# A change to a kernel

A Trainium2 kernel in Tile. Each change is traced through the code before it is run; then its result is given, and at the end why.

## The inputs

From the reference program:

~~~python
D_MODEL = 1024
BATCH = 1
SEQ = 512
DEPTH = 4
DEC_BATCH = 8
DEC_SEQ = 4
PAST_LEN = 4096
PAGE_SIZE = 128
N_MIXERS = 4
N_POOL_L = (DEPTH + 3) // 4
N_CONV_L = (DEPTH + 2) // 4
N_GM_L = (DEPTH + 1) // 4
N_SC_L = DEPTH // 4
POOL_WINDOWS = (2, 4, 8, 16)
N_POOL_GROUPS = len(POOL_WINDOWS)
POOL_GROUP = D_MODEL // N_POOL_GROUPS
POOL_BUF = max(POOL_WINDOWS) - 1
CONV_WIDTH = 31
D_CONV = D_MODEL
CONV_BUF = CONV_WIDTH - 1
CHUNK = 128
D_GM = D_MODEL
N_GM_GROUPS = 4
GM_GROUP = D_GM // N_GM_GROUPS
SC_WIDTH = 3
SC_BUF = SC_WIDTH - 1
D_FF = -(-8 * D_MODEL // (3 * 256)) * 256
EPS = 1e-6
kernel_name = 'hybrid_pool_conv_gmlp_shortconv_decode_step'
_drawn_inputs = setup_inputs
def setup_inputs(seed: int = 0) -> dict:
    key = jax.random.key(seed)
    ks = iter(jax.random.split(key, 40))
    f32 = jnp.float32
    def nrm(shape, scale):
        return jax.random.normal(next(ks), shape, f32) * scale
    def gain(shape):
        return 1.0 + nrm(shape, 0.1)
    D = D_MODEL
    return {
        'x_prompt': nrm((BATCH, SEQ, D), 1.0),
        'x_sample': nrm((DEC_BATCH, DEC_SEQ, D), 1.0),
        'state_pool': nrm((N_POOL_L, DEC_BATCH, POOL_BUF, D), 1.0),
        'state_conv': nrm((N_CONV_L, DEC_BATCH, CONV_BUF, D_CONV), 0.5),
        'state_shortconv': nrm((N_SC_L, DEC_BATCH, SC_BUF, D), 1.0),
        'norm_mix': gain((DEPTH, D)),
        'norm_ffn': gain((DEPTH, D)),
        'norm_final': gain((D,)),
        'pool_w': nrm((N_POOL_L, N_POOL_GROUPS, POOL_GROUP, POOL_GROUP), POOL_GROUP ** -0.5),
        'pool_scale': gain((N_POOL_L, D)),
        'conv_w_in': nrm((N_CONV_L, D, 2 * D_CONV), D ** -0.5),
        'conv_b_in': nrm((N_CONV_L, 2 * D_CONV), 0.02),
        'conv_dw': nrm((N_CONV_L, CONV_WIDTH, D_CONV), CONV_WIDTH ** -0.5),
        'conv_dw_b': nrm((N_CONV_L, D_CONV), 0.02),
        'conv_ln_g': gain((N_CONV_L, D_CONV)),
        'conv_ln_b': nrm((N_CONV_L, D_CONV), 0.02),
        'conv_w_out': nrm((N_CONV_L, D_CONV, D), D_CONV ** -0.5),
        'gm_w_in': nrm((N_GM_L, D, 2 * D_GM), D ** -0.5),
        'gm_ln_g': gain((N_GM_L, D_GM)),
        'gm_ln_b': nrm((N_GM_L, D_GM), 0.02),
        'gm_w_s': nrm((N_GM_L, N_GM_GROUPS, CHUNK, CHUNK), CHUNK ** -0.5),
        'gm_b_s': gain((N_GM_L, N_GM_GROUPS, CHUNK)),
        'gm_w_out': nrm((N_GM_L, D_GM, D), D_GM ** -0.5),
        'sc_w_in': nrm((N_SC_L, D, 3 * D), D ** -0.5),
        'sc_conv': nrm((N_SC_L, SC_WIDTH, D), SC_WIDTH ** -0.5),
        'sc_w_out': nrm((N_SC_L, D, D), D ** -0.5),
        'ffn_w_in': nrm((DEPTH, D, 2 * D_FF), D ** -0.5),
        'ffn_w_out': nrm((DEPTH, D_FF, D), D_FF ** -0.5),
    }
def setup_inputs(seed=0):
    import zlib
    import numpy as np
    out = dict(_drawn_inputs(seed))
    spreads = {}
    factors = {'conv_b_in': 2.752, 'conv_ln_b': 4.567, 'gm_ln_b': 2.86}
    for name, (base, spread) in spreads.items():
        noise = np.random.default_rng([zlib.crc32(name.encode()), seed]).standard_normal(out[name].shape)
        drawn = base * np.exp(spread * noise) if base else spread * noise
        out[name] = __import__('jax').numpy.asarray(drawn.astype(out[name].dtype))
    for name, factor in factors.items():
        out[name] = (out[name] * factor).astype(out[name].dtype)
    return out
~~~

## The kernel

This version passes the check below.

~~~python
from contextlib import ExitStack
import concourse.bass as bass
import concourse.tile as tile
from concourse import mybir
from concourse._compat import with_exitstack
from concourse.masks import make_identity
F32 = mybir.dt.float32
F32R = mybir.dt.float32r
I32 = mybir.dt.int32
AF = mybir.ActivationFunctionType
ALU = mybir.AluOpType
PSUM = bass.MemoryType.PSUM
P = 128
D = 1024
NC = D // P
SEQ = 512
DB, DS = 8, 4
NS = DB * DS
DFF = 2816
NF = DFF // P
HF = NF // 2
DEPTH = 4
EPS = 1e-6
WIN = (2, 4, 8, 16)
PB, CB, SB = 15, 30, 2
CW, SW = 31, 3
CH = 128
NG = 4
HP = SEQ // 2
HW = (HP, HP + NS)
HO = (0, HP)
NT = SEQ + NS
TW = HP + NS
C_MIX = 0
C_FFN = C_MIX + DEPTH * NC
C_FIN = C_FFN + DEPTH * NC
C_PSC = C_FIN + NC
C_CB = C_PSC + NC
C_DW = C_CB + 2 * NC
C_DWB = C_DW + CW * NC
C_LNG = C_DWB + NC
C_LNB = C_LNG + NC
C_SC = C_LNB + NC
N_COL = C_SC + SW * NC
PM = {
    "first": (0, P, P), "same": (512, P, P), "new": (1024, NS, NS),
    "state": (1152, NS, DB * PB), "prev": (1280, 16, P),
}
PM_COLS = 1536
@with_exitstack
def trunk_kernel(
    ctx: ExitStack,
    tc: tile.TileContext,
    xA, xB, xt, xs, g0, pmc, par, st_pool, st_conv, st_sc,
    w_pool, w_cin, w_cout, w_gin, w_gout, w_sin, w_sout, w_fin, w_fout,
    gm_g, gm_b, wsT, wsS, gm_bs,
    o_y, o_pp, o_ps, o_psn, o_cp, o_cs, o_vp, o_vs, o_sp, o_ss,
):
    nc = tc.nc
    A, B = 0, 1
    cp = ctx.enter_context(tc.tile_pool(name="cp", bufs=1))
    ap = ctx.enter_context(tc.tile_pool(name="ap", bufs=NBUF))
    wp = ctx.enter_context(tc.tile_pool(name="wp", bufs=WBUF))
    sp = ctx.enter_context(tc.tile_pool(name="sp", bufs=1))
    pp = ctx.enter_context(tc.tile_pool(name="pp", bufs=8, space=PSUM))
    ctx.enter_context(tc.manual_schedule())
    dve, act, pool = nc.vector, nc.scalar, nc.gpsimd
    def T(name, dt=F32):
        return ap.tile([P, TW], dt, tag="A", name=name)
    def PS(name):
        return pp.tile([P, 512], F32, tag="ps", name=name)
    def b3(v, n=DB):
        return v.rearrange("p (b l) -> p b l", b=n)
    x = [cp.tile([P, NC, HW[h]], F32, tag=f"x{h}", name=f"x{h}") for h in (A, B)]
    colsT = cp.tile([P, N_COL], F32, tag="par", name="colsT")
    cpre = cp.tile([P, NC, CB], F32, tag="cpre", name="cpre")
    ones = cp.tile([P, P], F32, tag="ones", name="ones")
    dve.memset(ones, 1.0)
    def col(i):
        return colsT[:, i : i + 1]
    class Step:
        def __init__(self, loads, mm, evac, flush=False, fill=0.0):
            self.loads, self.mm, self.evac = loads, mm, evac
            self.flush, self.fill = flush, fill
    class Load:
        def __init__(self, src, n, name, share=0):
            self.src, self.n, self.name, self.share = src, n, name, share
            self.raw = self.hi = self.lo = None
        def dma(self):
            self.raw = wp.tile([P, 1024], F32, tag="raw", name=f"raw_{self.name}")[:, : self.n]
            nc.sync.dma_start(self.raw, self.src)
        def split(self):
            n, k = self.n, self.n - self.share
            raw = self.raw
            self.hi = wp.tile([P, 1024], F32R, tag="hi", name=f"hi_{self.name}")[:, :n]
            act.copy(self.hi, raw)
            self.lo = wp.tile([P, 1024], F32R, tag="lo", name=f"lo_{self.name}")[:, :n]
            dve.tensor_sub(self.lo[:, :k], raw[:, :k], self.hi[:, :k].bitcast(F32))
            if self.share:
                pool.tensor_sub(self.lo[:, k:], raw[:, k:], self.hi[:, k:].bitcast(F32))
        def tiles(self):
            for k in range(self.n // P):
                s = slice(k * P, (k + 1) * P)
                yield self.hi[:, s], self.lo[:, s]
    class Stream:
        def __init__(self):
            self.steps, self.loads = [], []
            self.nd = self.ns = 0
            self.pending, self.jobs, self.credit = [], [], 0.0
        def add(self, loads, mm, evac, flush=False, fill=0.0):
            for l in loads:
                if l not in self.loads[-6:]:
                    self.loads.append(l)
            self.steps.append(Step(loads, mm, evac, flush, fill))
        def do(self, fn):
            self.steps.append(fn)
        def job(self, gen):
            self.jobs.append(gen)
        def background(self, budget):
            self.credit = min(self.credit + budget, 2 * budget)
            while self.jobs and self.credit > 0:
                try:
                    v = next(self.jobs[0])
                except StopIteration:
                    self.jobs.pop(0)
                    continue
                if v is None:
                    return
                self.credit -= v
        def drain(self):
            while self.jobs:
                for _ in self.jobs.pop(0):
                    pass
        def advance(self):
            self.pending = [g for g in self.pending if next(g, self) is not self]
        def run(self):
            cur = -1
            for st in self.steps:
                if not isinstance(st, Step):
                    st()
                    continue
                for l in st.loads:
                    cur = max(cur, self.loads.index(l))
                while self.nd < min(cur + 1 + AHEAD, len(self.loads)):
                    self.loads[self.nd].dma()
                    self.nd += 1
                while self.ns < min(cur + 1 + AHEAD, len(self.loads)):
                    self.loads[self.ns].split()
                    self.ns += 1
                while self.nd < min(cur + 1 + AHEAD + WBUF, len(self.loads)):
                    self.loads[self.nd].dma()
                    self.nd += 1
                if st.flush:
                    while self.pending:
                        self.advance()
                ps = st.mm([t for l in st.loads for t in l.tiles()])
                self.advance()
                self.pending.append(st.evac(ps))
                self.background(st.fill)
            while self.pending:
                self.advance()
    S = Stream()
    def mm(wt, acts, halves, name):
        ps = {h: PS(f"ps_{name}_{h}") for h in halves}
        last = len(wt) - 1
        for k, (hi, lo) in enumerate(wt):
            for i, (w, part) in enumerate(((hi, 0), (hi, 1), (lo, 0))):
                for h in halves:
                    nc.tensor.matmul(
                        ps[h][:, : HW[h]],
                        w,
                        acts[h][k][part][:, : HW[h]],
                        start=(k == 0 and i == 0),
                        stop=(k == last and i == 2),
                    )
        return ps
    def rsqrt_(ms, shape_of, mk):
        wi, t = mk("ri"), mk("rt")
        wv, tv = shape_of(wi), shape_of(t)
        dve.tensor_scalar(wv.bitcast(I32), ms.bitcast(I32), 1, None, op0=ALU.logical_shift_right)
        dve.tensor_scalar(wv.bitcast(I32), wv.bitcast(I32), -1, -575186465, op0=ALU.mult, op1=ALU.add)
        for k in (64.0, 16.0, 4.0):
            dve.scalar_tensor_tensor(tv, wv, k, wv, op0=ALU.mult, op1=ALU.mult)
            dve.tensor_mul(tv, tv, ms)
            dve.scalar_tensor_tensor(wv, tv, -3.0, wv, op0=ALU.add, op1=ALU.mult)
        return wi
    def col_rsqrt(acc, h, name):
        w = HW[h]
        ps = PS(f"st_{name}")
        nc.tensor.matmul(ps[:, :w], ones, acc[:, :w], start=True, stop=True)
        ms = T(f"ms_{name}")
        dve.tensor_scalar(ms[:, :w], ps[:, :w], 1.0 / D, EPS, op0=ALU.mult, op1=ALU.add)
        return rsqrt_(ms[:, :w], lambda t: t[:, :w], lambda n: T(f"{n}_{name}"))
    class Norm:
        def __init__(self, gcol, name):
            self.g, self.name = gcol, name
            self.acc = [None, None]
            self.hs = [[None] * NC, [None] * NC]
            self.r = [None, None]
            self.sq = {}
        def square(self, h, c):
            w = HW[h]
            q = self.sq[h, c] = T(f"sq_{self.name}_{h}_{c}")
            act.activation(q[:, :w], x[h][:, c, :], AF.Square)
        def add_square(self, h, c, eng):
            w = HW[h]
            q = self.sq.pop((h, c))
            if c == 0:
                self.acc[h] = q
            else:
                eng.tensor_add(self.acc[h][:, :w], self.acc[h][:, :w], q[:, :w])
        def hi(self, h, c):
            t = T(f"hH_{self.name}_{h}_{c}", F32R)
            act.activation(t[:, : HW[h]], x[h][:, c, :], AF.Identity, scale=col(self.g + c))
            self.hs[h][c] = (t, None)
        def lo(self, h, c):
            w = HW[h]
            hi = self.hs[h][c][0]
            t = T(f"hL_{self.name}_{h}_{c}", F32R)
            dve.scalar_tensor_tensor(
                t[:, :w], x[h][:, c, :], col(self.g + c), hi[:, :w].bitcast(F32),
                op0=ALU.mult, op1=ALU.subtract,
            )
            self.hs[h][c] = (hi, t)
        def finish(self, h):
            if self.r[h] is None:
                self.r[h] = col_rsqrt(self.acc[h], h, f"{self.name}_{h}")
    def feed(n, hcs, eng):
        for h, c in hcs:
            n.hi(h, c)
        for h, c in hcs:
            n.square(h, c)
        yield
        for h, c in hcs:
            n.lo(h, c)
        for h, c in hcs:
            n.add_square(h, c, eng)
    def split(src, w, name):
        hi = T(f"H_{name}", F32R)
        lo = T(f"L_{name}", F32R)
        act.copy(hi[:, :w], src)
        return hi, lo
    def split_lo(parts, src, w, eng):
        hi, lo = parts
        eng.tensor_sub(lo[:, :w], src, hi[:, :w].bitcast(F32))
    def add_x(ps, h, c):
        w = HW[h]
        dve.tensor_add(x[h][:, c, :], ps[:, :w], x[h][:, c, :])
    def cols_of(src, name, share):
        return [Load(src[:, i], 1024, f"{name}_{i}", share) for i in range(2)]
    def ffn(layer, n, nxt, halves=(0, 1), rel=False, fill=(0.0, 0.0), tail=0):
        eng = pool if rel else dve
        hn = "".join(map(str, halves))
        for pi, (j0, j1) in enumerate(((0, HF), (HF, NF))):
            K = j1 - j0
            acts = [[None] * K, [None] * K]
            sil = {}
            def gate_evac(ps, j):
                for h in halves:
                    n.finish(h)
                for h in halves:
                    w = HW[h]
                    t = sil[j, h] = T(f"t_{layer}_{j}_{h}")
                    dve.tensor_mul(t[:, :w], ps[h][:, :w], n.r[h][:, :w])
                    act.activation(t[:, :w], t[:, :w], AF.Silu)
                yield
            def up_evac(ps, j, acts, j0):
                q = {}
                for h in halves:
                    w = HW[h]
                    q[h] = T(f"q_{layer}_{j}_{h}")
                    dve.tensor_mul(q[h][:, :w], ps[h][:, :w], n.r[h][:, :w])
                for h in halves:
                    w = HW[h]
                    t = sil.pop((j, h))
                    eng.tensor_mul(q[h][:, :w], q[h][:, :w], t[:, :w])
                    acts[h][j - j0] = split(q[h][:, :w], w, f"p_{layer}_{j}_{h}")
                yield
                for h in halves:
                    w = HW[h]
                    split_lo(acts[h][j - j0], q[h][:, :w], w, eng)
            for j in range(j0, j1):
                lg, lu = cols_of(w_fin[layer, j], f"fi{layer}_{j}_{hn}", 320 if rel else 0)
                S.add([lg], lambda wt, j=j: mm(wt, n.hs, halves, f"g{layer}_{j}"),
                      lambda ps, j=j: gate_evac(ps, j), flush=(j == j0), fill=fill[0])
                S.add([lu], lambda wt, j=j: mm(wt, n.hs, halves, f"u{layer}_{j}"),
                      lambda ps, j=j, acts=acts, j0=j0: up_evac(ps, j, acts, j0), fill=fill[0])
            def out_evac(ps, m, hs, last):
                for h in hs:
                    add_x(ps[h], h, m)
                if last and layer + 1 < DEPTH:
                    yield from feed(nxt, [(h, m) for h in hs], eng)
                elif last:
                    for h in hs:
                        nxt.square(h, m)
                    yield
                    for h in hs:
                        nxt.add_square(h, m, eng)
                yield
            ks = (j0 + (K + 1) // 2, j1)
            lds = []
            for m in range(NC):
                src = w_fout[layer, m]
                nm = f"fo{layer}_{pi}_{m}_{hn}"
                lds.append([
                    Load(src[:, a * P : b * P], (b - a) * P, f"{nm}_{a}", 192 if rel else 0)
                    for a, b in ((j0, ks[0]), ks)
                ])
            seq = [(m, halves) for m in range(NC)]
            if pi == 1 and tail:
                seq = [(m, halves) for m in range(NC - tail)]
                seq += [(m, (h,)) for h in halves for m in range(NC - tail, NC)]
            for i, (m, hs) in enumerate(seq):
                S.add(lds[m],
                      lambda wt, m=m, hs=hs, acts=acts: mm(wt, acts, hs, f"o{layer}_{pi}_{m}"),
                      lambda ps, m=m, hs=hs, last=(pi == 1): out_evac(ps, m, hs, last),
                      flush=(i == 0), fill=fill[1])
    def out_proj(src, acts, n, name, halves=(0, 1), rel=False, fill=0.0, between=None):
        hn = "".join(map(str, halves))
        eng = pool if rel else dve
        def evac(ps, m):
            for h in halves:
                add_x(ps[h], h, m)
            yield from feed(n, [(h, m) for h in halves], eng)
        for q in range(NC // 2):
            for i, l in enumerate(cols_of(src[q], f"{name}_{q}_{hn}", 320 if rel else 0)):
                m = 2 * q + i
                S.add([l], lambda wt, m=m: mm(wt, acts, halves, f"{name}_{m}"),
                      lambda ps, m=m: evac(ps, m), flush=(m == 0), fill=fill)
                if between:
                    between(m)
    blocks = [(A, 0, P), (A, P, P), (B, 0, P), (B, P, P), (B, HP, NS)]
    consts = cp.tile([P, PM_COLS], F32, tag="consts", name="pm")
    def pm(g, kind):
        o, n, _ = PM[kind]
        return consts[:, o + g * n : o + (g + 1) * n]
    def q4(t):
        return [t[:, 256 * g : 256 * (g + 1)] for g in range(NG)]
    ht = []
    t = wp.tile([P, 1024], F32, tag="hi", name="ht_0")
    nc.sync.dma_start(t, xt[0])
    ht.append(q4(t))
    ht.append([T(f"ht_1_{g}") for g in range(NG)])
    for g in range(NG):
        act.dma_start(ht[1][g][:, :256], q4(xt[1])[g])
    gBt = wp.tile([P, 1024], F32, tag="lo", name="gB")
    nc.sync.dma_start(gBt, g0.partition_broadcast(P)[:, 0, :])
    gB = q4(gBt)
    act.dma_start(consts, pmc)
    wpool = [Load(w_pool[:, i], 1024, f"pool{i}") for i in range(2)]
    for l in wpool:
        l.dma()
    nc.sync.dma_start(x[A], xA)
    act.dma_start(colsT, par)
    for b in (2, 3):
        ht.append([T(f"ht_{b}_{g}") for g in range(NG)])
        for g in range(NG):
            act.dma_start(ht[b][g][:, :256], q4(xt[b])[g])
    ht.append([T(f"ht_4_{g}") for g in range(NG)])
    stt = [T(f"stp_{g}") for g in range(NG)]
    for g in range(NG):
        pool.dma_start(ht[4][g][:NS, :256], q4(xs)[g])
        pool.dma_start(stt[g][: DB * PB, :256], q4(st_pool)[g])
    nf0 = Norm(C_FFN, "f0")
    def pool_half(h):
        w = HW[h]
        bl = [b for b in range(5) if blocks[b][0] == h]
        nb = len(bl)
        mv = sp.tile([P, nb, 2], F32, tag=f"pmv{h}", name=f"pmv{h}")
        dve.memset(mv, 1.0)
        for i, b in enumerate(bl):
            n = blocks[b][2]
            st = sp.tile([P, NG, 6], F32, tag=f"pst{b}", name=f"pst{b}")
            for g in range(NG):
                dve.bn_stats(out=st[:n, g, :], in_=ht[b][g][:n, :256])
            dve.bn_aggr(out=mv[:n, i, :], in_=st[:n])
            yield 1.4
        ms = sp.tile([P, nb], F32, tag=f"pms{h}", name=f"pms{h}")
        dve.tensor_mul(ms, mv[:, :, 0], mv[:, :, 0])
        dve.scalar_tensor_tensor(ms, ms, EPS, mv[:, :, 1], op0=ALU.add, op1=ALU.add)
        rs = rsqrt_(ms, lambda t: t, lambda n: sp.tile([P, nb], F32, tag=f"p{n}{h}", name=f"p{n}{h}"))
        yield 2.5
        for g in range(NG):
            for i, b in enumerate(bl):
                n = blocks[b][2]
                v = ht[b][g][:n, :256]
                dve.scalar_tensor_tensor(
                    v, v, rs[:n, i : i + 1], gB[g][:n, :256], op0=ALU.mult, op1=ALU.mult
                )
                gs = slice(256 * g, 256 * (g + 1))
                if b == 3:
                    nc.sync.dma_start(o_pp[:, gs], v[P - PB :])
                if b == 4:
                    nc.sync.dma_start(o_psn[:, gs], v)
            yield 1.0
        dact = [None] * NC
        def means(c):
            g = c // 2
            pd = PS(f"pd_{h}_{c}")
            mms = []
            for b in bl:
                _, o, n = blocks[b]
                if n == P:
                    mms.append((ht[b], P, o, P, pm(g, "first" if b == 0 else "same"), True))
                    if b > 0:
                        mms.append((ht[b - 1], P, o, 16, pm(g, "prev"), False))
                else:
                    mms.append((ht[b], NS, o, NS, pm(g, "new")[:NS], True))
                    mms.append((stt, DB * PB, o, NS, pm(g, "state")[: DB * PB], False))
            for i, (t, k, o, n, rhs, start) in enumerate(mms):
                nc.tensor.matmul(
                    pd[:, o : o + n], t[g][:k, (c % 2) * P : (c % 2 + 1) * P], rhs,
                    start=start, stop=(i + 1 == len(mms) or mms[i + 1][5]),
                )
            return pd
        def dsplit(c, pd):
            dact[c] = split(pd[:, :w], w, f"d_{h}_{c}")
            split_lo(dact[c], pd[:, :w], w, dve)
        def project(c):
            g = c // 2
            src = wpool[g // 2]
            wt = []
            for k in range(2):
                s = slice((g % 2) * 512 + k * 256 + (c % 2) * P, (g % 2) * 512 + k * 256 + (c % 2 + 1) * P)
                wt.append((src.hi[:, s], src.lo[:, s]))
            return mm(wt, {h: dact[2 * g : 2 * g + 2]}, (h,), f"pw_{c}")[h]
        def residual(c, ps):
            dve.scalar_tensor_tensor(
                x[h][:, c, :], ps[:, :w], col(C_PSC + c), x[h][:, c, :], op0=ALU.mult, op1=ALU.add
            )
            return feed(nf0, [(h, c)], pool)
        pend = []
        for c in range(0, NC, 2):
            pds = [means(c), means(c + 1)]
            yield None
            for i in range(2):
                dsplit(c + i, pds[i])
                yield 0.5
        if h == A:
            for l in wpool:
                l.split()
        prev = None
        for c in range(0, NC, 2):
            pss = [project(c), project(c + 1)]
            yield None
            fs = [residual(c, pss[0]), residual(c + 1, pss[1])]
            for f in fs:
                next(f)
            yield 0.8
            for f in fs:
                next(f, None)
            yield 0.8
    S.do(lambda: [None for _ in pool_half(A)])
    def load_b():
        act.dma_start(x[B], xB)
        act.dma_start(o_ps, st_pool.rearrange("(b l) d -> b l d", b=DB)[:, DS:, :])
        S.job(pool_half(B))
    S.do(load_b)
    n1 = Norm(C_MIX + NC, "n1")
    ffn(0, nf0, n1, (A,), fill=FILL0)
    S.do(S.drain)
    ext = [[None] * NC, [None] * NC]
    cv = [[None] * NC, [None] * NC]
    accm = [None, None]
    cact = [[None] * NC, [None] * NC]
    LS = CB + DS
    def conv_in(h, fill):
        w = HW[h]
        sig, exts = {}, {}
        def gate_evac(ps, c):
            n1.finish(h)
            t = sig[c] = T(f"ct_{h}_{c}")
            dve.tensor_mul(t[:, :w], ps[h][:, :w], n1.r[h][:, :w])
            act.activation(t[:, :w], t[:, :w], AF.Sigmoid, bias=col(C_CB + NC + c))
            yield
        def a_mm(wt, c):
            e = ext[h][c] = T(f"ce_{h}_{c}")
            if h == A:
                pool.memset(e[:, :CB], 0.0)
            else:
                pool.tensor_copy(e[:, :CB], cpre[:, c, :])
                es = exts[c] = T(f"cs_{c}")
                nc.sync.dma_start(es[:, : DB * LS], st_conv[c])
            return mm(wt, n1.hs, (h,), f"ca_{c}")
        def a_evac(ps, c):
            e = ext[h][c]
            q = T(f"cq_{h}_{c}")
            t = sig.pop(c)
            dve.tensor_mul(q[:, :w], ps[h][:, :w], n1.r[h][:, :w])
            ba = col(C_CB + c)
            ev = None
            if h == B:
                ev = b3(exts[c][:, : DB * LS])
                dve.scalar_tensor_tensor(
                    ev[:, :, CB:], b3(q[:, HP:w]), ba, b3(t[:, HP:w]), op0=ALU.add, op1=ALU.mult
                )
            dve.scalar_tensor_tensor(
                e[:, CB : CB + HP], q[:, :HP], ba, t[:, :HP], op0=ALU.add, op1=ALU.mult
            )
            if h == A:
                pool.tensor_copy(cpre[:, c, :], e[:, HP : HP + CB])
            else:
                nc.sync.dma_start(o_cp[:, c, :], e[:, HP : HP + CB])
                nc.sync.dma_start(o_cs[:, c], ev[:, :, DS:])
            S.job(conv_taps(h, c, e, ev))
            if c == NC - 1:
                S.job(conv_norm(h))
            yield
        for c in range(NC):
            la, lg = cols_of(w_cin[c], f"ci{c}_{h}", 320)
            S.add([lg], lambda wt, c=c: mm(wt, n1.hs, (h,), f"cg_{c}"),
                  lambda ps, c=c: gate_evac(ps, c), flush=(c == 0), fill=fill)
            S.add([la], lambda wt, c=c: a_mm(wt, c), lambda ps, c=c: a_evac(ps, c), fill=fill)
    def conv_taps(h, c, e, ev):
        w = HW[h]
        cc = cv[h][c] = T(f"cc_{h}_{c}")
        c2 = T(f"c2_{h}_{c}")
        outs = (cc[:, :HP], c2[:, :HP])
        prs = []
        if ev is not None:
            for t in range(DS):
                pr = T(f"cw_{c}_{t}")
                pv = b3(pr[:, : DB * CW])
                taps = colsT[:, C_DW + c : C_DW + CW * NC : NC].unsqueeze(1).to_broadcast([P, DB, CW])
                pool.tensor_mul(pv, ev[:, :, t : t + CW], taps)
                prs.append(pv)
        for k in range(CW):
            o = outs[k % 2]
            wk = col(C_DW + k * NC + c)
            src = e[:, k : k + HP]
            if k == 0:
                dve.tensor_scalar(o, src, wk, col(C_DWB + c), op0=ALU.mult, op1=ALU.add)
            elif k == 1:
                dve.tensor_scalar(o, src, wk, None, op0=ALU.mult)
            else:
                dve.scalar_tensor_tensor(o, src, wk, o, op0=ALU.mult, op1=ALU.add)
            if k % 2:
                yield 0.8
        if ev is not None:
            for t, pv in enumerate(prs):
                so = b3(cc[:, HP:w])[:, :, t : t + 1]
                dve.tensor_reduce(so, pv, axis=mybir.AxisListType.X, op=ALU.add)
            pool.tensor_scalar(cc[:, HP:w], cc[:, HP:w], col(C_DWB + c), None, op0=ALU.add)
            yield 1.2
        dve.tensor_add(outs[0], outs[0], outs[1])
        if c == 0:
            accm[h] = T(f"cm_{h}")
            act.copy(accm[h][:, :w], cc[:, :w])
        else:
            pool.tensor_add(accm[h][:, :w], accm[h][:, :w], cc[:, :w])
        yield 0.7
    def conv_norm(h):
        w = HW[h]
        yield None
        pm_ = PS(f"cmean_{h}")
        nc.tensor.matmul(pm_[:, :w], ones, accm[h][:, :w], start=True, stop=True)
        yield None
        mu = T(f"cmu_{h}")
        dve.tensor_scalar(mu[:, :w], pm_[:, :w], 1.0 / D, None, op0=ALU.mult)
        av = T(f"cva_{h}")
        sq = []
        for c in range(NC):
            cc = cv[h][c][:, :w]
            dve.tensor_sub(cc, cc, mu[:, :w])
            s = av if c == 0 else T(f"csq_{h}_{c}")
            act.activation(s[:, :w], cc, AF.Square)
            if c:
                pool.tensor_add(av[:, :w], av[:, :w], s[:, :w])
            yield 0.4
        yield None
        yield None
        rs = col_rsqrt(av, h, f"cln_{h}")
        yield 5.0
        for c in range(NC):
            cc = cv[h][c][:, :w]
            dve.tensor_mul(cc, cc, rs[:, :w])
            act.activation(cc, cc, AF.Silu, bias=col(C_LNB + c), scale=col(C_LNG + c))
            cact[h][c] = split(cc, w, f"cn_{h}_{c}")
            yield 0.4
            if c:
                split_lo(cact[h][c - 1], cv[h][c - 1][:, :w], w, dve)
                yield 0.4
        split_lo(cact[h][NC - 1], cv[h][NC - 1][:, :w], w, dve)
    nf1 = Norm(C_FFN + NC, "f1")
    n2 = Norm(C_MIX + 2 * NC, "n2")
    conv_in(A, FILLZ)
    ffn(0, nf0, n1, (B,), rel=True, fill=FILLR)
    S.do(S.drain)
    conv_in(B, FILLZ)
    out_proj(w_cout, cact, nf1, "co", (A,), rel=True, fill=FILLZ)
    ffn(1, nf1, n2, (A,), rel=True, fill=FILLR)
    S.do(S.drain)
    out_proj(w_cout, cact, nf1, "co", (B,))
    ffn(1, nf1, n2, (B,))
    gk = {}
    def gm_consts():
        k = cp.tile([P, PM_COLS], F32, tag="consts", name="gk")
        ws = k[:, :512].rearrange("p (g t) -> p g t", g=NG)
        bs = k[:, 512:1024].rearrange("p (g t) -> p g t", g=NG)
        wss = k[:NS, 1024:1152].rearrange("p (g t) -> p g t", g=NG)
        ident = k[:, 1152:1280]
        make_identity(nc, ident)
        nc.sync.dma_start(ws, wsT)
        nc.sync.dma_start(wss, wsS)
        nc.sync.dma_start(bs, gm_bs.partition_broadcast(P))
        for g in range(NG):
            for w_, n in ((ws, CH), (wss, NS)):
                pool.affine_select(
                    out=w_[:, g, :], in_=w_[:, g, :], pattern=[[1, n]],
                    compare_op=ALU.is_ge, fill=0.0, base=0, channel_multiplier=-1,
                )
        gk.update(ws=ws, bs=bs, wss=wss, ident=ident)
        for nm, src in (("g", gm_g), ("b", gm_b)):
            gk["ln" + nm] = []
            for g in range(NG):
                t = T(f"ln{nm}{g}")
                nc.sync.dma_start(t[:, :256], q4(src)[g].partition_broadcast(P)[:, 0, :])
                gk["ln" + nm].append(t)
    S.do(gm_consts)
    vT = [[None] * NG for _ in blocks]
    bst = [sp.tile([P, NG, 6], F32, tag=f"bst{b}", name=f"bst{b}") for b in range(5)]
    uu = [[None] * NC, [None] * NC]
    vf = [[None] * NC, [None] * NC]
    gact = [[None] * NC, [None] * NC]
    def gm_evac(ps, m):
        for h in (A, B):
            n2.finish(h)
        for h in (A, B):
            w = HW[h]
            t = T(f"gt_{m}_{h}")
            dve.tensor_mul(t[:, :w], ps[h][:, :w], n2.r[h][:, :w])
            act.activation(t[:, :w], t[:, :w], AF.Gelu_apprx_tanh)
            if m < NC:
                vf[h][m] = t
            else:
                uu[h][m - NC] = t
        yield
        if m < NC and m % 2:
            q = m // 2
            pts = {}
            for bb in ((0, 1), (2, 3), (4,)):
                pt = PS(f"vt_{q}_{bb[0]}")
                for j, b in enumerate(bb):
                    h, o, n = blocks[b]
                    pts[b] = pt[:n, j * 256 : (j + 1) * 256]
                    for i in range(2):
                        nc.tensor.transpose(
                            pts[b][:, i * P : (i + 1) * P], vf[h][2 * q + i][:, o : o + n], gk["ident"]
                        )
            yield
            for b, (h, o, n) in enumerate(blocks):
                v = vT[b][q] = T(f"vT_{b}_{q}")
                act.copy(v[:n, :256], pts[b])
            for b, (h, o, n) in enumerate(blocks):
                dve.bn_stats(out=bst[b][:n, q, :], in_=vT[b][q][:n, :256])
            if q == NG - 1:
                S.job(gm_norm())
    def gm_norm():
        mv = sp.tile([P, 5, 2], F32, tag="mv", name="mv")
        dve.memset(mv, 1.0)
        for b, (h, o, n) in enumerate(blocks):
            dve.bn_aggr(out=mv[:n, b, :], in_=bst[b][:n])
        ms = sp.tile([P, 5], F32, tag="gms", name="gms")
        dve.tensor_scalar(ms, mv[:, :, 1], EPS, None, op0=ALU.add)
        rs = rsqrt_(ms, lambda t: t, lambda n: sp.tile([P, 5], F32, tag=f"g{n}", name=f"g{n}"))
        yield 3.0
        for g in range(NG):
            for b, (h, o, n) in enumerate(blocks):
                v = vT[b][g][:n, :256]
                dve.tensor_scalar(
                    v, v, mv[:n, b, 0:1], rs[:n, b : b + 1], op0=ALU.subtract, op1=ALU.mult
                )
            yield 1.5
            for b, (h, o, n) in enumerate(blocks):
                v = vT[b][g][:n, :256]
                (pool if b in (0, 2) else dve).tensor_mul(v, v, gk["lng"][g][:n, :256])
            yield 1.1
            for b, (h, o, n) in enumerate(blocks):
                v = vT[b][g][:n, :256]
                (pool if b in (0, 2) else dve).tensor_add(v, v, gk["lnb"][g][:n, :256])
                if b == 3:
                    nc.sync.dma_start(o_vp[:, g * 256 : (g + 1) * 256], v)
                if b == 4:
                    nc.sync.dma_start(o_vs[:, g * 256 : (g + 1) * 256], v)
            yield 1.1
    def mix_mm(c, h):
        g = c // 2
        pmx = PS(f"mix_{c}_{h}")
        for b, (hb, o, n) in enumerate(blocks):
            if hb == h:
                nc.tensor.matmul(
                    pmx[:, o : o + n], vT[b][g][:n, (c % 2) * P : (c % 2 + 1) * P],
                    gk["ws"][:, g, :] if n == P else gk["wss"][:, g, :], start=True, stop=True,
                )
        return pmx
    def mix_evac(pmx, c, h):
        g = c // 2
        w = HW[h]
        y = T(f"gy_{c}_{h}")
        bs = gk["bs"]
        dve.tensor_add(
            b3(y[:, :HP], 2), b3(pmx[:, :HP], 2), bs[:, g : g + 1, :].to_broadcast([P, 2, CH])
        )
        if h == B:
            dve.tensor_add(
                b3(y[:, HP:w]), b3(pmx[:, HP:w]), bs[:, g : g + 1, :DS].to_broadcast([P, DB, DS])
            )
        dve.tensor_mul(y[:, :w], y[:, :w], uu[h][c][:, :w])
        gact[h][c] = split(y[:, :w], w, f"gy_{c}_{h}")
        return y
    def mix_evacs(pss, hs, c):
        ys = {h: mix_evac(pss[h], c, h) for h in hs}
        yield
        for h in hs:
            split_lo(gact[h][c], ys[h][:, : HW[h]], HW[h], pool if h == A else dve)
    def mix_step(c, hs=(0, 1)):
        S.add([], lambda wt: {h: mix_mm(c, h) for h in hs}, lambda ps: mix_evacs(ps, hs, c), flush=False)
    nf2 = Norm(C_FFN + 2 * NC, "f2")
    for q in range(NC):
        for i, l in enumerate(cols_of(w_gin[q], f"gi{q}", 0)):
            m = 2 * q + i
            S.add([l], lambda wt, m=m: mm(wt, n2.hs, (A, B), f"gv_{m}"),
                  lambda ps, m=m: gm_evac(ps, m), flush=(m == 0), fill=4.5)
            if m == 2 * NC - 3:
                S.do(S.drain)
            if m >= 2 * NC - 2:
                for c in range(4 * i, 4 * i + 4):
                    mix_step(c, (A,))
    out_proj(w_gout, gact, nf2, "go", (A,), between=lambda m: mix_step(m, (B,)))
    out_proj(w_gout, gact, nf2, "go", (B,))
    n3 = Norm(C_MIX + 3 * NC, "n3")
    ffn(2, nf2, n3)
    r2 = [None, None]
    sext = [[None] * NC, [None] * NC]
    sexs = [None] * NC
    sconv = [[None] * NC, [None] * NC]
    sact = [[None] * NC, [None] * NC]
    sgate = {}
    LS3 = SB + DS
    def cg_evac(ps, c):
        for h in (A, B):
            n3.finish(h)
            w = HW[h]
            if c == 0:
                r2[h] = T(f"r2_{h}")
                dve.tensor_mul(r2[h][:, :w], n3.r[h][:, :w], n3.r[h][:, :w])
            t = sgate[h] = T(f"st_{h}_{c}")
            dve.tensor_mul(t[:, :w], ps[h][:, :w], r2[h][:, :w])
        yield
    def xv_mm(wt, c):
        for h in (A, B):
            e = sext[h][c] = T(f"se_{h}_{c}")
            if h == A:
                pool.memset(e[:, :SB], 0.0)
        es = sexs[c] = T(f"ss_{c}")
        nc.sync.dma_start(es[:, : DB * LS3], st_sc[c])
        return mm(wt, n3.hs, (A, B), f"sx_{c}")
    def taps3(out, view, c):
        dve.tensor_scalar(out, view(0), col(C_SC + c), None, op0=ALU.mult)
        for k in range(1, SW):
            dve.scalar_tensor_tensor(
                out, view(k), col(C_SC + k * NC + c), out, op0=ALU.mult, op1=ALU.add
            )
    def xv_evac(ps, c):
        for h in (A, B):
            dve.tensor_mul(sext[h][c][:, SB : SB + HP], ps[h][:, :HP], sgate[h][:, :HP])
        w = HW[B]
        ev = b3(sexs[c][:, : DB * LS3])
        dve.tensor_mul(ev[:, :, SB:], b3(ps[B][:, HP:w]), b3(sgate[B][:, HP:w]))
        pool.tensor_copy(sext[B][c][:, :SB], sext[A][c][:, HP : HP + SB])
        nc.sync.dma_start(o_sp[:, c, :], sext[B][c][:, HP : HP + SB])
        nc.sync.dma_start(o_ss[:, c], ev[:, :, DS:])
        yield
        for h in (A, B):
            y = sconv[h][c] = T(f"sy_{h}_{c}")
            taps3(y[:, :HP], lambda k: sext[h][c][:, k : k + HP], c)
        taps3(b3(y[:, HP:w]), lambda k: ev[:, :, k : k + DS], c)
    def bg_evac(ps, c):
        ts = {}
        for h in (A, B):
            w = HW[h]
            t = ts[h] = T(f"sg_{h}_{c}")
            dve.tensor_mul(t[:, :w], ps[h][:, :w], n3.r[h][:, :w])
        for h in (A, B):
            w = HW[h]
            t = ts[h]
            dve.tensor_mul(t[:, :w], t[:, :w], sconv[h][c][:, :w])
            sact[h][c] = split(t[:, :w], w, f"sy_{h}_{c}")
        yield
        for h in (A, B):
            split_lo(sact[h][c], ts[h][:, : HW[h]], HW[h], dve)
    for c in range(NC):
        lc, lx = cols_of(w_sin[c], f"si{c}", 0)
        S.add([lc], lambda wt, c=c: mm(wt, n3.hs, (A, B), f"sc_{c}"),
              lambda ps, c=c: cg_evac(ps, c), flush=(c == 0))
        S.add([lx], lambda wt, c=c: xv_mm(wt, c), lambda ps, c=c: xv_evac(ps, c))
        if c % 2 == 1:
            for i, l in enumerate(cols_of(w_sin[NC + c // 2], f"sb{c}", 0)):
                S.add([l], lambda wt, cb=c - 1 + i: mm(wt, n3.hs, (A, B), f"sbg_{cb}"),
                      lambda ps, cb=c - 1 + i: bg_evac(ps, cb))
    nf3 = Norm(C_FFN + 3 * NC, "f3")
    out_proj(w_sout, sact, nf3, "so")
    nl = Norm(C_FIN, "nl")
    ffn(3, nf3, nl, tail=2)
    S.run()
    for h in (A, B):
        nl.finish(h)
        w = HW[h]
        for c in range(NC):
            y = T(f"y_{h}_{c}")
            dve.scalar_tensor_tensor(
                y[:, :w], x[h][:, c, :], col(C_FIN + c), nl.r[h][:, :w], op0=ALU.mult, op1=ALU.mult
            )
            (nc.sync if c % 2 else act).dma_start(o_y[c, :, HO[h] : HO[h] + w], y[:, :w])
WBUF = 4
AHEAD = 3
NBUF = 110
FILL0 = (1.5, 2.0)
FILLZ = 1.5
FILLR = (1.6, 2.2)
_OUTS = [
    (NC, P, NT), (PB, D), (DB, PB - DS, D), (NS, D), (P, NC, CB), (P, NC, DB, CB),
    (CH, D), (NS, D), (P, NC, SB), (P, NC, DB, SB),
]
def _pool_matrix():
    import numpy as np
    out = np.zeros((P, PM_COLS), np.float32)
    s, t = np.arange(P)[:, None], np.arange(P)[None, :]
    for g, win in enumerate(WIN):
        same = ((s <= t) & (t - s < win)) / win - (s == t)
        first = ((s <= t) & (t - s < win)) / np.minimum(win, t + 1) - (s == t)
        prev = (t + P - s < win) / win
        b, e = s // DS, t // DS
        new = ((b == e) & (s <= t) & (t - s < win)) / win - (s == t)
        state = ((s // PB == e) & (t % DS + PB - s % PB < win)) / win
        for name, m in (("same", same), ("first", first), ("prev", prev), ("new", new), ("state", state)):
            o, n, rows = PM[name]
            out[:rows, o + g * n : o + (g + 1) * n] = m[:rows, :n]
    return out
def _layout(i):
    import numpy as np
    a = {k: np.asarray(v) for k, v in i.items()}
    c = np.ascontiguousarray
    xt = np.concatenate([a["x_prompt"].reshape(SEQ, D), a["x_sample"].reshape(NS, D)], 0)
    fm = xt.T.reshape(NC, P, NT).transpose(1, 0, 2)
    def cols(m):
        m = m.reshape(-1, NC, P)
        return m.transpose(2, 0, 1).reshape(P, -1)
    par = np.concatenate(
        [
            cols(a["norm_mix"]), cols(a["norm_ffn"]), cols(a["norm_final"]), cols(a["pool_scale"]),
            cols(a["conv_b_in"]), cols(a["conv_dw"]), cols(a["conv_dw_b"]), cols(a["conv_ln_g"]),
            cols(a["conv_ln_b"]), cols(a["sc_conv"]),
        ],
        1,
    )
    def state(s, n):
        s = np.concatenate([s[0], np.zeros((DB, DS, D), s.dtype)], 1)
        return c(s.transpose(2, 0, 1).reshape(NC, P, DB * (n + DS)))
    def units(w, order):
        M = w.shape[1]
        t = w.reshape(NC, P, M // P, P)[:, :, order, :]
        t = t.reshape(NC, P, len(order) // 2, 2, P)
        return c(t.transpose(2, 1, 3, 0, 4).reshape(len(order) // 2, P, 2, 1024))
    pair = lambda n: [k * n + j for j in range(n) for k in range(2)]
    w_pool = a["pool_w"][0].reshape(NG, 2, P, 256).transpose(2, 0, 1, 3).reshape(P, 2, 1024)
    gin = list(range(NC, 2 * NC)) + list(range(NC))
    sin = [o for j in range(NC) for o in (NC + j, 2 * NC + j)] + list(range(NC))
    w_fin = np.stack([units(a["ffn_w_in"][l], pair(NF)) for l in range(DEPTH)])
    fo = a["ffn_w_out"].reshape(DEPTH, NF, P, NC, P)
    w_fout = fo.transpose(0, 3, 2, 1, 4).reshape(DEPTH, NC, P, NF * P)
    ws = a["gm_w_s"][0]
    wsT = ws.transpose(2, 0, 1)
    wsS = np.zeros((DB, DS, NG, DB, DS), ws.dtype)
    for b in range(DB):
        wsS[b, :, :, b, :] = ws[:, :DS, :DS].transpose(2, 0, 1)
    ident = list(range(NC))
    return dict(
        xA=c(fm[:, :, :HP]), xB=c(fm[:, :, HP:]), xt=c(xt[:SEQ].reshape(SEQ // P, P, D)), xs=c(xt[SEQ:]), g0=a["norm_mix"][:1], pmc=_pool_matrix(), par=c(par),
        st_pool=a["state_pool"].reshape(DB * PB, D), st_conv=state(a["state_conv"], CB),
        st_sc=state(a["state_shortconv"], SB),
        w_pool=c(w_pool), w_cin=units(a["conv_w_in"][0], pair(NC)),
        w_cout=units(a["conv_w_out"][0], ident), w_gin=units(a["gm_w_in"][0], gin),
        w_gout=units(a["gm_w_out"][0], ident), w_sin=units(a["sc_w_in"][0], sin),
        w_sout=units(a["sc_w_out"][0], ident), w_fin=c(w_fin), w_fout=c(w_fout),
        gm_g=a["gm_ln_g"], gm_b=a["gm_ln_b"], wsT=c(wsT), wsS=c(wsS.reshape(NS, NG, NS)),
        gm_bs=a["gm_b_s"][0],
    )
def kernel(**inputs):
    import numpy as np
    import concourse.bacc as _bacc
    import concourse.tile as _tile
    from concourse import mybir as _mybir
    from concourse.bass_utils import run_bass_kernel_spmd as _run
    laid = _layout(inputs)
    nc = _bacc.Bacc("TRN2", target_bir_lowering=False, num_devices=1)
    arrays, args = {}, []
    for name, v in laid.items():
        arrays[f"in_{name}"] = v
        args.append(nc.dram_tensor(f"in_{name}", v.shape, _mybir.dt.from_np(v.dtype), kind="ExternalInput").ap())
    for i, shape in enumerate(_OUTS):
        args.append(nc.dram_tensor(f"out_{i}", shape, F32, kind="ExternalOutput").ap())
    with _tile.TileContext(nc) as tc:
        trunk_kernel(tc, *args)
    r = _run(nc, [arrays], core_ids=[0])
    y, pp, ps, psn, cp, cs, vp, vs, sp, ss = (r.results[0][f"out_{i}"] for i in range(len(_OUTS)))
    y = y.reshape(D, NT).T
    c = np.ascontiguousarray
    def pst(t):
        return c(t.transpose(2, 1, 0).reshape(1, 1, -1, D))
    def sst(t):
        return c(t.transpose(2, 3, 1, 0).reshape(1, DB, -1, D))
    return (
        c(y[:SEQ].reshape(1, SEQ, D)), c(y[SEQ:].reshape(DB, DS, D)), pp.reshape(1, 1, PB, D), np.concatenate([ps, psn.reshape(DB, DS, D)], 1)[None], pst(cp), sst(cs),
        vp.reshape(1, 1, CH, D), vs.reshape(1, DB, DS, D), pst(sp), sst(ss),
    )
~~~

## The check

Each version is built for the chip and then run in the instruction-level simulator with its race detector on. The run must end, and the outputs must be finite and agree with the reference within bounds. A version can fail by a data race, a semaphore race, a deadlock, NaN or inf, wrong values, a read of memory that it has not written, or a refusal by the build. The simulator fills memory that was never written with NaN and refuses most reads of bytes that still belong to an earlier tile. Tile gives a tile its slot at its first write; tiles of one tag take their slots in the order in which the code first writes them, while other ready work may be reordered; a deadlock over slots is found when the kernel is built.

## Change 1, to the kernel above

~~~diff
--- before.py
+++ after.py
@@ -60,7 +60,7 @@
     A, B = 0, 1
     cp = ctx.enter_context(tc.tile_pool(name="cp", bufs=1))
     ap = ctx.enter_context(tc.tile_pool(name="ap", bufs=NBUF))
-    wp = ctx.enter_context(tc.tile_pool(name="wp", bufs=WBUF))
+    wp = ctx.enter_context(tc.tile_pool(name="wp", bufs=1))
     sp = ctx.enter_context(tc.tile_pool(name="sp", bufs=1))
     pp = ctx.enter_context(tc.tile_pool(name="pp", bufs=8, space=PSUM))
     ctx.enter_context(tc.manual_schedule())
@@ -87,14 +87,15 @@
             self.src, self.n, self.name, self.share = src, n, name, share
             self.raw = self.hi = self.lo = None
         def dma(self):
-            self.raw = wp.tile([P, 1024], F32, tag="raw", name=f"raw_{self.name}")[:, : self.n]
+            self.raw = wp.tile([P, 1024], F32, tag="raw", name=f"raw_{self.name}", bufs=NRAW)[:, : self.n]
             nc.sync.dma_start(self.raw, self.src)
-        def split(self):
+        def high(self):
+            self.hi = wp.tile([P, 1024], F32R, tag="hi", name=f"hi_{self.name}", bufs=AHI + 1)[:, : self.n]
+            act.copy(self.hi, self.raw)
+        def low(self):
             n, k = self.n, self.n - self.share
             raw = self.raw
-            self.hi = wp.tile([P, 1024], F32R, tag="hi", name=f"hi_{self.name}")[:, :n]
-            act.copy(self.hi, raw)
-            self.lo = wp.tile([P, 1024], F32R, tag="lo", name=f"lo_{self.name}")[:, :n]
+            self.lo = wp.tile([P, 1024], F32R, tag="lo", name=f"lo_{self.name}", bufs=ALO + 1)[:, :n]
             dve.tensor_sub(self.lo[:, :k], raw[:, :k], self.hi[:, :k].bitcast(F32))
             if self.share:
                 pool.tensor_sub(self.lo[:, k:], raw[:, k:], self.hi[:, k:].bitcast(F32))
@@ -105,7 +106,7 @@
     class Stream:
         def __init__(self):
             self.steps, self.loads = [], []
-            self.nd = self.ns = 0
+            self.nd = self.nh = self.nl = 0
             self.pending, self.jobs, self.credit = [], [], 0.0
         def add(self, loads, mm, evac, flush=False, fill=0.0):
             for l in loads:
@@ -133,6 +134,22 @@
                     pass
         def advance(self):
             self.pending = [g for g in self.pending if next(g, self) is not self]
+        def fetch(self, cur):
+            end = len(self.loads)
+            hi, lo = min(cur + 1 + AHI, end), min(cur + 1 + ALO, end)
+            while self.nl < lo or self.nh < hi:
+                if self.nl < self.nh and self.nl < lo:
+                    self.loads[self.nl].low()
+                    self.nl += 1
+                    continue
+                while self.nd < min(self.nl + NRAW, end):
+                    self.loads[self.nd].dma()
+                    self.nd += 1
+                self.loads[self.nh].high()
+                self.nh += 1
+            while self.nd < min(self.nl + NRAW, end):
+                self.loads[self.nd].dma()
+                self.nd += 1
         def run(self):
             cur = -1
             for st in self.steps:
@@ -141,15 +158,7 @@
                     continue
                 for l in st.loads:
                     cur = max(cur, self.loads.index(l))
-                while self.nd < min(cur + 1 + AHEAD, len(self.loads)):
-                    self.loads[self.nd].dma()
-                    self.nd += 1
-                while self.ns < min(cur + 1 + AHEAD, len(self.loads)):
-                    self.loads[self.ns].split()
-                    self.ns += 1
-                while self.nd < min(cur + 1 + AHEAD + WBUF, len(self.loads)):
-                    self.loads[self.nd].dma()
-                    self.nd += 1
+                self.fetch(cur)
                 if st.flush:
                     while self.pending:
                         self.advance()
@@ -337,17 +346,18 @@
     def q4(t):
         return [t[:, 256 * g : 256 * (g + 1)] for g in range(NG)]
     ht = []
-    t = wp.tile([P, 1024], F32, tag="hi", name="ht_0")
+    t = wp.tile([P, 1024], F32, tag="hi", name="ht_0", bufs=AHI + 1)
     nc.sync.dma_start(t, xt[0])
     ht.append(q4(t))
     ht.append([T(f"ht_1_{g}") for g in range(NG)])
     for g in range(NG):
         act.dma_start(ht[1][g][:, :256], q4(xt[1])[g])
-    gBt = wp.tile([P, 1024], F32, tag="lo", name="gB")
+    gBt = wp.tile([P, 1024], F32, tag="lo", name="gB", bufs=ALO + 1)
     nc.sync.dma_start(gBt, g0.partition_broadcast(P)[:, 0, :])
     gB = q4(gBt)
     act.dma_start(consts, pmc)
     wpool = [Load(w_pool[:, i], 1024, f"pool{i}") for i in range(2)]
+    wps = {}
     for l in wpool:
         l.dma()
     nc.sync.dma_start(x[A], xA)
@@ -418,11 +428,8 @@
             split_lo(dact[c], pd[:, :w], w, dve)
         def project(c):
             g = c // 2
-            src = wpool[g // 2]
-            wt = []
-            for k in range(2):
-                s = slice((g % 2) * 512 + k * 256 + (c % 2) * P, (g % 2) * 512 + k * 256 + (c % 2 + 1) * P)
-                wt.append((src.hi[:, s], src.lo[:, s]))
+            s = slice((c % 2) * P, (c % 2 + 1) * P)
+            wt = [[t[:, s] for t in wps[g, k]] for k in range(2)]
             return mm(wt, {h: dact[2 * g : 2 * g + 2]}, (h,), f"pw_{c}")[h]
         def residual(c, ps):
             dve.scalar_tensor_tensor(
@@ -437,8 +444,11 @@
                 dsplit(c + i, pds[i])
                 yield 0.5
         if h == A:
-            for l in wpool:
-                l.split()
+            for g in range(NG):
+                for k in range(2):
+                    v = wpool[g // 2].raw[:, (g % 2) * 512 + k * 256 : (g % 2) * 512 + (k + 1) * 256]
+                    wps[g, k] = split(v, 256, f"wp_{g}_{k}")
+                    split_lo(wps[g, k], v, 256, dve)
         prev = None
         for c in range(0, NC, 2):
             pss = [project(c), project(c + 1)]
@@ -812,8 +822,7 @@
                 y[:, :w], x[h][:, c, :], col(C_FIN + c), nl.r[h][:, :w], op0=ALU.mult, op1=ALU.mult
             )
             (nc.sync if c % 2 else act).dma_start(o_y[c, :, HO[h] : HO[h] + w], y[:, :w])
-WBUF = 4
-AHEAD = 3
+NRAW, AHI, ALO = 4, 3, 2
 NBUF = 110
 FILL0 = (1.5, 2.0)
 FILLZ = 1.5
~~~

### Trace

1. The hunks in order.
- `wp` gets `bufs=1`; depth now comes per tile.
- `Load.dma` uses tag `raw` with `NRAW` = 4 slots. `split` becomes `high` (tag `hi`, `AHI + 1` = 4 slots) and `low` (tag `lo`, `ALO + 1` = 3 slots).
- Counters `nd`, `nh`, `nl`.
- New `fetch(cur)` orders `dma`, `high` and `low`.
- `run` calls `fetch(cur)`.
- `ht_0` sits in `hi` (4 slots), `gB` in `lo` (3 slots); new dict `wps`.
- `project` reads `wps[g, k]` slices.
- The pool weights are split into 16 tag `A` tiles instead of `hi`/`lo`.
- Constants 4, 3, 2; `NBUF` stays 110.

2. Does `tile()` accept `bufs=`? Its definition is not printed, so the verdict does not rest on it. All tiles of one tag pass the same count: `raw` 4, `hi` 4 (`ht_0` included), `lo` 3 (`gB` included). The pool drops from 12 to 11 slots of 4 KiB, so SBUF use shrinks.

3. `project` values. `wps[g, k]` holds raw columns `(g%2)*512 + k*256` to +256 of `wpool[g // 2]`. The slice `(c % 2) * P` inside it gives the old offset `(g%2)*512 + k*256 + (c%2)*P`. For c=7: g=3, k=1, columns 896..1023 in both versions. The order (hi, lo) matches `for k, (hi, lo) in enumerate(wt)`. `split` writes `[:, :256]` and `split_lo` fills lo. Both run in `pool_half(A)`, which completes before job B is queued. The operands are SBUF on ScalarE and VectorE, F32R outputs as elsewhere. Indices agree.

4. `fetch`, first trip, cur=0: hi=4, lo=3. The loop emits dma 0..3, high0, low0, dma4, high1, low1, dma5, high2, low2, dma6, high3. It ends at nl=3, nh=4. Raw j needs raw j-4 released. dma4 follows low0, the last reader of raw0. Raw0..3 take two free slots plus those of `wpool`, whose readers (step 3) are already written. In steady state, cur=c emits low(c+2), then dma(c+6), then high(c+3). Raw of load c+3 was fetched earlier, since `nd` = nl+4. At the end both bounds clip at `end`, and every load has its hi and lo before `tiles()`, because nl ≥ cur+1. Raw is closed.

5. Startup occupants. `hi` order is ht_0, hi0, hi1, hi2, hi3; hi3 needs the slot of `ht_0`. `ht[0]` is read only for half A: `bl` = [0,1], plus `ht[b - 1]` at b=1. Half B reads `ht[1]` as prev, a tag `A` tile. So hi3 is served.
`lo` order is gB, lo0, lo1, lo2 with 3 slots. `low2` is written in the first `fetch` and needs a free slot. `gB` is still to be read by job `pool_half(B)`: `dve.scalar_tensor_tensor(v, v, rs..., gB[g][:n, :256], ...)`. That job is emitted in `self.background(st.fill)`, after the step's `mm`. Is this a cycle? low2 can take whichever slot frees first. lo0 is freed by the matmuls of step 0, which need hi0, lo0 and `nf0.hs[A]`, all written before low2. TensorE does not need low2 for step 0. With slots from a free pool, low2 gets lo0's slot after step 0. While gB lives, `lo` works with two slots: lo(c+2) needs lo(c) released by the matmuls of step c, which come later in code but on TensorE. These are single-load steps, whose PSUM tile needs only evacuations from far earlier steps (8 banks). No cycle forms there.

6. Had the old kernel the same startup load? It pinned more. With 4 slots, `lo` held gB, lo_pool0 and lo_pool1, all needed by job B, leaving one slot for stream splits 0..3 written before step 0. lo1 needed lo0 freed by step 0, lo2 needed step 1. Step 1 needs only lo1, which is earlier. That passed, so free-pool allocation or reordering of ready work already resolves such waits, and step 5's mechanism is consistent with it. When does gB free? Budget 1.5 per step against yields 1.4×3, 2.5, 1.0×4 totals about 10.7, so near step 7 of 22, before the first two-load step.

7. Two-load steps in `ffn` out. `lds[m]` holds two loads L, L+1, so cur = L+1 and `fetch` writes lo up to L+3 and hi up to L+4 before `mm`. Slots: the step needs lo L, L+1; lo L+2 takes the third; lo L+3 waits for lo L, released by this step's matmuls. hi L+4 waits likewise for hi L. The old code wrote up to L+4 in both tags with 4 slots, the same overshoot of one. Do these matmuls depend on anything written after the blocked low/high? At i=0, `if st.flush: while self.pending: self.advance()` comes after `fetch` and emits the last `split_lo(acts...)`, on `dve` when `rel` is false, behind the blocked low(L+3). The matmuls on lo L use k=0..5 of `acts`. K=11 and the first load spans 6 chunks, while the pending `split_lo` belongs to j-j0=10, read in load L+1. Load L's matmuls therefore finish without it and free lo L and hi L. The chain resolves even in strict order.

8. PSUM in those steps. The step's banks need earlier `add_x` evacuations. `evac` of step i-1 is started in `advance()` after `mm` of step i, so at most two steps (4 banks) plus a stats bank are held. The banks taken come from steps whose evacuation precedes the blocked write. Eight suffice.

9. The tail of `ffn(3, ..., tail=2)`: seq ends (6,A), (7,A), (6,B), (7,B). `l not in self.loads[-6:]` keeps the reused loads single. Four loads must be live at once, but `lo` has 3 slots. Loads of m=6 are X, X+1 and those of m=7 are X+2, X+3 = end-1. `lo` X+3 is written in `fetch` at step (6,A), cur = X+1, lo bound X+4. It needs a slot while lo X, X+1, X+2 hold all three. lo X and X+1 are read again in step (6,B). lo X+2 is read in (7,A) and (7,B). The earliest release is lo X in step (6,B), whose matmuls are written after those of (7,A), and (7,A) needs lo X+3 for k=6..10. The Trainium skill, "TensorE: Matmul & The Clock Gate", states that matmuls start and end in program order on the engine. In written order this is a cycle: low(X+3) waits for (6,B), which stands behind (7,A), which waits for low(X+3). The old 4 slots held all four loads; `hi` still does.

10. Can reordering break it? If Tile hoists (6,B) ahead of the stalled matmuls of (7,A), lo X frees: (6,B) needs only `acts[B]`, already written, and a PSUM tile. `ps` tiles are first written in code order, and (7,A)'s tile is first written by `(hi, 0)` at k=0 from load X+2, which is available. So that rule does not forbid hoisting. Against it stands `ctx.enter_context(tc.manual_schedule())`, whose definition is not printed; the kernel's hand-placed yields and budgets order each engine by code position. Step 6 needs correcting on this point: it is explained by free-pool allocation alone for the splits. Job B's VectorE work follows the stalled lows and is reached once steps 0..2 run on TensorE. It shows no reordering.

11. Weighing. Values, operands, space and raw rotation close in steps 2-4 and 7-8. The tail needs four live `lo` tiles in three slots, and in written order that is a slot deadlock found at build. The escape is a hoist of (6,B) over (7,A), possible only if the schedule is not held to code order. The forecast is a deadlock at the last FFN's tail.

Verdict before the run: it deadlocks (chance of passing: 27 in 100).

### Result

The version deadlocked.

~~~text
DeadlockException: Deadlock detected!
Tile lo_fo3_1_7_01_17_25993 (needed by I-25994, InstTensorTensor from kernel.py::99) is waiting for a slot of tag 'lo' of pool 'wp' (bufs=3); all of that tag's slots are held by lo_fo3_1_6_01_11_25905, lo_fo3_1_6_01_17_25909, lo_fo3_1_7_01_11_25989.
If the tiles on a line above must be live at the same time, raise bufs= for their tag or give some of them another tag.
  line 912, in kernel: with _tile.TileContext(nc) as tc:
~~~

## Trying a fix

Step 9 found it: the waiting `lo_fo3_1_7_01_17` is X+3, the three holders are X, X+1 and X+2, and `bufs=3` is the change's `ALO + 1`. The repair must cut the tail's live set to three or fewer; `tail=1` does so without giving back the saved slot.

~~~diff
--- before.py
+++ after.py
@@ -812,5 +812,5 @@
     out_proj(w_sout, sact, nf3, "so")
     nl = Norm(C_FIN, "nl")
-    ffn(3, nf3, nl, tail=2)
+    ffn(3, nf3, nl, tail=1)
     S.run()
     for h in (A, B):
~~~

With `tail=1` step m=6 runs both halves at once, so lo X frees after its matmuls and X+3 takes that slot; only the two m=7 loads are reused. This is the slot order of m=6 in `ffn(2, nf2, n3)`, which the build already got past. Space is unchanged and the norm still adds columns in order. The remaining risk is a race or wrong value that the deadlock hid, which looks small. Chance of passing: 92 in 100.

The patched version passed the check.

The run confirms that three `lo` slots hold the shorter tail and that no second fault shows; the patched version was not run on a chip. `tail=1` cures the fault, and the smaller tag stays. The repair did not have to cut the tail's live set: the message also names a larger `bufs=` for the tag or another tag for some of the tiles, and neither was tried here. It gives up the half-by-half order for m=6, so only (7,B) is left after the last half-A step.

## Why change 1 failed

The rule comes from the message: tiles that are live together need as many `bufs` in their tag. The count of four comes from the code, where half B of the tail reuses the loads of half A. In the first kernel the same tail was protected by `WBUF = 4`.

On a chip. The build stops while the instructions are being ordered, so no program exists and nothing reaches a chip.

The trace in hindsight. Step 9 decided it, by the right cause. Step 6 left reordering open as an explanation and step 10 withdrew it.

Step 2 left the unprinted `bufs=` argument of `tile()` open; the message prints the count for tag `lo`, which settles it. Step 10 rested on the unprinted `tc.manual_schedule()`; the result shows that no hoist of (6,B) over (7,A) freed a slot. The patched version keeps the change's slot counts and passed, which bears out steps 5 and 7: the waits at startup and in the ordinary two-load steps resolve. The trace named no second fault, and the passing run shows none.

To carry over. When a change lowers the slot count of a tag or lengthens the life of its tiles, count the tiles of that tag that must be live at once, and not only the lookahead depth. A place where a later step reuses an earlier load, such as an interleaved tail, can need more slots than the steps around it.
